# A change to a kernel

A Trainium2 kernel in raw Bass. Each change is traced through the code before it is run; then its result is given, and at the end why.

## The inputs

From the reference program:

~~~python
D_MODEL = 1024
BATCH = 1
SEQ = 256
DEPTH = 4
DEC_BATCH = 8
DEC_SEQ = 1
PAST_LEN = 1024
PAGE_SIZE = 128
N_MIXERS = 3
N_A = (DEPTH + 2) // 3
N_B = (DEPTH + 1) // 3
N_C = DEPTH // 3
EPS = 1e-6
F32 = jnp.float32
M_DINNER = 2 * D_MODEL
M_HEADDIM = 64
M_HEADS = M_DINNER // M_HEADDIM
M_GROUPS = 4
M_DSTATE = 128
M_CONV = 4
M_GN = M_GROUPS * M_DSTATE
M_CONV_DIM = M_DINNER + 2 * M_GN
M_PROJ = M_DINNER + M_CONV_DIM + M_HEADS
M_CHUNK = 128
N_HEADS = 16
HEAD_DIM = D_MODEL // N_HEADS
KV_HEADS = 4
HPG = N_HEADS // KV_HEADS
KV_DIM = KV_HEADS * HEAD_DIM
CMP_BLOCK = 32
CMP_STRIDE = 16
SEL_BLOCK = 64
SEL_TOPK = 16
WINDOW = 512
SEL_QBLK = 32
WIN_QBLK = 128
NSA_PROJ = N_HEADS * HEAD_DIM + 6 * KV_DIM + 3 * N_HEADS
SCALE = HEAD_DIM ** -0.5
REL_BUCKETS = 32
REL_MAX_DIST = 128
H_DK = 128
H_HEADS = D_MODEL // H_DK
H_DV = D_MODEL // H_HEADS
H_CHUNK = 32
MOE_GROUPS = 4
MOE_EPG = 4
MOE_EXPERTS = MOE_GROUPS * MOE_EPG
MOE_TOPK = 2
MOE_FF = 512
~~~

The reference program's inputs, by name, type and shape:

~~~text
x_prompt: float32 [1, 256, 1024]
x_sample: float32 [8, 1, 1024]
state_ssm: float32 [2, 8, 32, 64, 128]
state_conv: float32 [2, 8, 3, 3072]
cache_kv_cmp: float32 [1, 80, 128, 2, 4, 64]
cache_kv_sel: float32 [1, 80, 128, 2, 4, 64]
cache_kv_win: float32 [1, 8, 512, 2, 4, 64]
state_hgrn: float32 [1, 8, 8, 128, 128]
page_table: int32 [8, 8]
norm_g: float32 [4, 2, 1024]
rel_table: float32 [32, 16]
m_w_in: float32 [2, 1024, 5152]
m_conv_w: float32 [2, 4, 3072]
m_conv_b: float32 [2, 3072]
m_dt_bias: float32 [2, 32]
m_a_log: float32 [2, 32]
m_d: float32 [2, 32]
m_norm_g: float32 [2, 2048]
m_w_out: float32 [2, 2048, 1024]
n_w_in: float32 [1, 1024, 2608]
n_q_g: float32 [1, 64]
n_k_g: float32 [1, 3, 64]
n_cmp_pe: float32 [1, 2, 32, 64]
n_cmp_w1: float32 [1, 2, 2048, 64]
n_cmp_w2: float32 [1, 2, 64, 64]
n_w_out: float32 [1, 1024, 1024]
h_w_in: float32 [1, 1024, 4096]
h_lb: float32 [4, 1024]
h_norm_g: float32 [1, 128]
h_w_out: float32 [1, 1024, 1024]
moe_w_rg: float32 [4, 1024, 4]
moe_b_rg: float32 [4, 4]
moe_w_re: float32 [4, 1024, 16]
moe_b_re: float32 [4, 16]
moe_w1: float32 [4, 16, 1024, 512]
moe_w3: float32 [4, 16, 1024, 512]
moe_w2: float32 [4, 16, 512, 1024]
~~~

## The kernel

This version passes the check below. Parts that the changes do not touch are left out, as marked.

~~~python
from contextlib import ExitStack, contextmanager
import numpy as np
import concourse.bass as bass
from concourse import mybir
ALU = mybir.AluOpType
ACT = mybir.ActivationFunctionType
AX = mybir.AxisListType
F32 = mybir.dt.float32
I32 = mybir.dt.int32
U32 = mybir.dt.uint32
D = 1024
LP = 256
NB = 8
T = LP + NB
KT = D // 128
# ... lines 16 to 30 left out
HH = 8
# ... lines 32 to 48 left out
def constants():
# ... lines 50 to 52 left out
    c["ones"] = np.ones((128, 128))
# ... lines 54 to 74 left out
    c["one_of"] = (np.arange(33)[None, :] == 1) * np.ones((128, 1))
# ... lines 76 to 128 left out
        self.bank = [ctx.enter_context(nc.psum_tensor(f"bank{i}", [128, 512], F32)) for i in range(8)]
# ... lines 130 to 160 left out
        self.core = core
# ... lines 162 to 181 left out
def build(nc, I, O):
    with ExitStack() as ctx:
        core = Core(nc, ctx)
        sb, count, bank = core.sb, core.count, core.bank
# ... lines 186 to 201 left out
        ident, ones = cst("ident"), cst("ones")
# ... lines 203 to 256 left out
        def first_norm():
            with ExitStack() as st:
                sq, rs = sb("f_sq", [128, KT, T], ctx=st), sb("f_rs", [128, T], ctx=st)
                with core.block() as block:
# ... lines 261 to 271 left out
                    def _(pe):
                        for c in range(KT):
                            pe.wait_ge(*act_done.at(c + 1))
                            mm = nc.tensor.matmul(bank[0][:, 0:T], ones, sq[:, c], start=(c == 0), stop=(c == KT - 1))
# ... lines 276 to 286 left out
        def route(layer, t, square):
            a = (layer * KT + t) * 20
            nc.tensor.matmul(bank[5][0:32, 0:T], w_rt[:, a:a + 32], uT[:, t], start=(t == 0), stop=(t == KT - 1), skip_group_check=True)
            return nc.tensor.matmul(bank[5][32:33, 0:T], ones[:, 0:1], square, start=(t == 0), stop=(t == KT - 1), skip_group_check=True)
# ... lines 291 to 294 left out
        env = dict(nc=nc, core=core, I=I, O=O, W=W, cst=cst, par=par, xT=xT, uT=uT, eps=eps, w_dt=w_dt, w_gl=w_gl,
                   w_rt=w_rt, scratch=scratch, linker=linker,
                   ident=ident, ones=ones, gain_x=gain_x, route=route,
# ... lines 298 to 316 left out
def ssd_layer(env, count, j, layer):
    (nc, core, I, O, W, cst, par, xT, uT, eps, scratch, linker, ident, ones, w_dt) = (
        env[k] for k in ("nc", "core", "I", "O", "W", "cst", "par", "xT", "uT", "eps", "scratch", "linker", "ident", "ones", "w_dt"))
    bank = core.bank
# ... lines 321 to 362 left out
    with ExitStack() as st:
# ... lines 364 to 398 left out
        with core.block() as block:
# ... lines 400 to 502 left out
            def _(pe):
# ... lines 504 to 598 left out
                def sums(g):
                    pe.wait_ge(*square_done.at(g + 1))
                    for k in range(4):
                        mm = nc.tensor.matmul(bank[7][32 * k:32 * k + 32, 0:T], ones[:, 0:32], zT[:, 4 * g + k], start=(g == 0), stop=(g == NG - 1))
                    if g == NG - 1:
                        mm.then_inc(*sums_made.one())
                def spread_sums():
                    pe.wait_ge(*sums_kept.at(1))
                    nc.tensor.matmul(bank[7][:, 0:T], ones, part[0], start=True, stop=True).then_inc(*sums_spread.one())
# ... lines 608 to 784 left out
            def _(dve):
# ... lines 786 to 886 left out
                for c in range(2):
                    link(nc.vector.tensor_tensor_scan(acT[:, 128 * c:128 * c + 128], ones[0:32], daT[:, 128 * c:128 * c + 128],
# ... lines 889 to 942 left out
def moe(env, layer):
    (nc, core, I, O, W, cst, par, xT, uT, eps, scratch, linker, ident, ones) = (
        env[k] for k in ("nc", "core", "I", "O", "W", "cst", "par", "xT", "uT", "eps", "scratch", "linker", "ident", "ones"))
    count, bank = core.count, core.bank
# ... lines 947 to 951 left out
    with ExitStack() as st:
# ... lines 953 to 1050 left out
        def sum_x(pe, norm, b):
            for c in range(KT):
                pe.wait_ge(*norm["x_squared"].at(c + 1))
                mm = nc.tensor.matmul(bank[b][:, 0:T], ones, x_sq[:, c], start=(c == 0), stop=(c == KT - 1))
# ... lines 1055 to 1069 left out
        with core.block() as block:
# ... lines 1071 to 1223 left out
            def _(pe):
# ... lines 1225 to 1229 left out
                def keep_on(chunks):
                    for k in chunks:
                        nc.tensor.matmul(bank[1][:, 0:T], ones, uT[:, k], start=True, stop=True)
                pe.wait_ge(*mark["group exponents"])
                keep_on(range(0, 3))
                pe.wait_ge(*mark["taken"])
                at = taken[:].rearrange("p t e -> p (t e)")
                nc.tensor.matmul(bank[0][:, 0:(TT + 1) * NE], cst("earlier"), at, start=True, stop=False)
                for d in range(1, TT + 1):
                    mm = nc.tensor.matmul(bank[0][:, d * NE:(TT + 1) * NE], ones, at[:, 0:(TT + 1 - d) * NE], start=False, stop=(d == TT))
                mm.then_inc(*pe_done.one())
                keep_on(range(3, 5))
# ... lines 1242 to 1441 left out
def nsa_layer(env, count):
    (nc, core, I, O, W, cst, par, xT, uT, eps, scratch, linker, ident, ones) = (
        env[k] for k in ("nc", "core", "I", "O", "W", "cst", "par", "xT", "uT", "eps", "scratch", "linker", "ident", "ones"))
    shared, bank = core.count, core.bank
# ... lines 1446 to 1474 left out
    with ExitStack() as layer:
        def sb(name, shape, dt=F32, ctx=layer):
            return core.sb("n_" + name, shape, dt, ctx)
        qT = sb("qT", [128, 8, T])
# ... lines 1479 to 1495 left out
        def normed_tile(j):
            return qT[:, j] if j < 8 else kvT[:, NORMED[j] - 8]
        with ExitStack() as st:
# ... lines 1499 to 1570 left out
            with core.block() as block:
# ... lines 1572 to 1616 left out
                def _(dve):
# ... lines 1618 to 1652 left out
                    def block_queries():
# ... lines 1654 to 1656 left out
                        for p in range(2):
                            for h in range(4):
                                for g2 in range(2):
                                    o = 8 * p + 2 * h + g2
                                    for odd in range(2):
                                        a = 32 * odd + 16 * odd + o
                                        V.tensor_copy(flat[64 * g2:64 * g2 + 64, p, a:a + 64 * 3 + 1:64],
                                                      qT[64 * g2:64 * g2 + 64, 4 * p + h, LP + odd:T:2]).then_inc(*q_blocked.one())
# ... lines 1665 to 1751 left out
                    for t in (1, 0):
                        back = slice(127, None, -1) if t == 0 else slice(255, 127, -1)
                        V.tensor_copy(qR[:, t], qT[:, :, back]).then_inc(*q_turned.one())
# ... lines 1755 to 1800 left out
                def _(pe):
# ... lines 1802 to 1820 left out
                    def tables():
                        pe.wait_ge(*tables_in.at(5))
                        pe.wait_ge(*pe_folded.at(4))
                        for kv in range(2):
                            mm = nc.tensor.matmul(bank[4][0:64, kv:kv + 1], dg[:, kv, 0:64], ones[:, 0:1], start=True, stop=True)
# ... lines 1826 to 1907 left out
                            for b in ORDER:
                                c = 32 * (b // 2)
                                mm = nc.tensor.matmul(bank[5][c:c + 32, 0:64], qblk[:, p, b], kcs[:, p, 64 * b:64 * b + 64],
                                                      start=(b % 2 == 0 and p == 0), stop=(b % 2 == 1 and p == 1), skip_group_check=True)
                        mm.then_inc(*scores_made.one())
                    def turn_gates():
                        pe.wait_ge(*turns_made.at(3))
                        for t in range(2):
                            mm = nc.tensor.transpose(bank[7][:, 128 + 48 * t:176 + 48 * t], gR[:, t], ident[0:48, 0:48])
                        mm.then_inc(*gate_turned.one())
                    def compress_prompt(kv, r0, r1):
                        if kv == 0 and r0 == 0:
                            pe.wait_ge(*w1_in.at(1))
                        for r in range(r0, r1):
                            for g2 in range(2):
                                rows = slice(64 * g2, 64 * g2 + 64)
                                mm = nc.tensor.matmul(bank[4 + 3 * g2][0:64, 32 * kv:32 * kv + 30], w1d[rows, kv, r],
                                                      kvT[rows, 2 * kv:2 * kv + 2, r:r + 16 * 14 + 1:16], start=(r == 0), stop=(r == 31))
                        if r1 == 32:
                            mm.then_inc(*hid_filled.one())
                    def keys_of_prompt():
                        pe.wait_ge(*hid_kept.at(5))
                        nc.tensor.matmul(bank[4][0:64, 0:64], cw2[:, 0], hidp[:, 0].rearrange("p g c -> p (g c)"), start=True, stop=True) \
                            .then_inc(*kk_filled.one())
                    def values_of_prompt():
                        for g in range(4):
                            mm = nc.tensor.matmul(bank[1][0:16, 64 * g:64 * g + 64], hidp[:, 1, g], cw2[:, 1], start=True, stop=True)
                        mm.then_inc(*kk_filled.one())
                    def sum_keys():
                        pe.wait_ge(*kk_done.at(1))
                        nc.tensor.matmul(bank[2][0:64, 0:64], ones64[0:64, 0:64], kk[:, 1], start=True, stop=True).then_inc(*kk_sums.one())
                    def prompt_cmp_scores():
                        pe.wait_ge(*kcp_done.at(4))
                        pe.wait_ge(*q_turned.at(2))
                        for t in range(2):
                            for hd in range(16):
                                p, h, g2 = hd // 8, hd % 8 // 2, hd % 2
                                rows = slice(64 * g2, 64 * g2 + 64)
                                o = 128 * t + 16 * (hd // 2)
                                mm = nc.tensor.matmul(bank[3 * g2][:, o:o + 16], qR[rows, t, 4 * p + h], kcp[rows, p], start=True, stop=True)
                        mm.then_inc(*c_filled.one())
                    def turn_prompt_cmp():
                        pe.wait_ge(*mark["cmp weights"])
                        for t in range(2):
                            for g in range(4):
                                mm = nc.tensor.matmul(bank[1 + t][:, 128 * g:128 * g + 128], p32[:, t, g].rearrange("p h c -> p (h c)"), turn[:],
                                                      start=True, stop=True)
                            mm.then_inc(*c_turned.one())
                    def weights():
                        turn_gates()
                        compress_prompt(0, 0, 32)
                        pe.wait_ge(*mark["pc"])
                        nc.tensor.transpose(bank[5][:, 0:128], pc[:].rearrange("p a b -> p (a b)"), ident)
                        nc.tensor.transpose(bank[5][:, 128:256], pcg[:].rearrange("p a b -> p (a b)"), ident).then_inc(*soft_pe.one())
                        pe.wait_ge(*mark["pcT"])
                        nc.tensor.matmul(bank[6][:, 0:NSEL], pcT[0:64, 0], cst("overlap")[0:64], start=True, stop=True).then_inc(*soft_pe.one())
                        pe.wait_ge(*mark["imp of heads"])
                        nc.tensor.matmul(bank[6][:, 32:32 + NSEL], cst("same_group"), imp[:, 0], start=True, stop=True).then_inc(*soft_pe.one())
                        compress_prompt(1, 0, 32)
                        pe.wait_ge(*mark["win weights"])
                        for k in range(4):
                            mm = nc.tensor.transpose(bank[2][:, 128 * k:128 * k + 128], sw[:, 128 * k:128 * k + 128], ident)
                        mm.then_inc(*soft_pe.one())
                        pe.wait_ge(*mark["sel weights"])
                        for k in range(2):
                            mm = nc.tensor.matmul(bank[3][0:8, 128 * k:128 * k + 128], cst("of_seq"), dg[:, k], start=True, stop=True)
                        mm.then_inc(*soft_pe.one())
                        for k in range(8):
                            mm = nc.tensor.transpose(bank[k // 4][:, 128 * (k % 4):128 * (k % 4) + 128], ss[:, 128 * k:128 * k + 128], ident)
                        mm.then_inc(*soft_pe.one())
                    def values(n):
                        four = range(n, n + 4)
                        for u in four:
                            pe.wait_ge(part_in[u % 8].sem, part_in[u % 8].start + 16 * landed[u])
                        win = of_window(n)
                        keys, k0 = (4, 8) if win else (8, 0)
                        for k in range(keys):
                            for u in four:
                                b, i = seq_of(u), u % NB
                                mm = nc.tensor.matmul(bank[4 + i // 4][32 * (i % 4):32 * (i % 4) + 16, 0:256], pT[:, k0 + k, 16 * b:16 * b + 16],
# ... lines 1988 to 1993 stand in the diff
                        for p in range(2):
                            mm = nc.tensor.matmul(bank[6 + p][:, 16 * b:16 * b + 16], orow[:, i, 128 * p:128 * p + 128], ident[0:16, 0:16],
                                                  start=False, stop=(i == NB - 1), skip_group_check=True)
                        if i == NB - 1:
                            mm.then_inc(*out_turned.one())
                    done = 0
                    for t in range(TILES + 1):
                        tile(t)
                        if done < len(NORMED) and NORMED[done] + 2 <= t:
                            sum_head(done)
                            done += 1
                    assert done == len(NORMED)
                    pe.wait_ge(*tile_taken.at(TILES + 1))
                    compress(0)
                    tables()
                    pe.wait_ge(*tables_kept.at(2))
                    pe.wait_ge(*strip_kept.at(1))
                    pe.wait_ge(*root_inv.at(2))
                    pe.wait_ge(*tables_kept.at(5))
                    for b in range(1, NB):
                        compress(b)
                        for j in range(3 * b - 3, min(3 * b, len(NORMED))):
                            spread_root(j)
                    pe.wait_ge(*normed.at(len(NORMED)))
                    pe.wait_ge(*hidden.at(2 * NB - 2))
                    scores(0)
                    second_layer()
                    kc_sum()
                    scores(4)
                    kc_spread_root()
                    for n in range(NB, 2 * NB, 4):
                        scores(n)
                    cmp_scores()
                    weights()
                    keys_of_prompt()
                    pe.wait_ge(*mark["new weights"])
                    kw = dict(stop=False, skip_group_check=True)
                    for p in range(2):
                        for br in range(2):
                            nc.tensor.matmul(bank[6 + p][:, 0:128], vnew[:, br, p], pn[:, br], start=(br == 0), **kw)
                        for q in range(4):
                            nc.tensor.matmul(bank[6 + p][:, 32 * q:32 * q + 32], vcs[:, q, 128 * p:128 * p + 128], pcT[:, 1, 32 * q:32 * q + 32],
                                             start=False, **kw)
                    sum_keys()
                    pe.wait_ge(*mark["turned"])
# ... lines 2039 to 2047 stand in the diff
                    for i in range(4, NB):
                        turn_rows(i)
                @block.scalar
                def _(act):
                    def take(t):
                        act.wait_ge(*tile_filled.at(t + 1))
                        m = t - 1
                        if t and m % 2 and m // 2 < used_slots - 2:
                            act.sem_inc(*W.free[(first + m // 2) % SLOTS].one())
                        if t == 0:
                            nc.scalar.activation(glT[:], bank[0][0:48, 0:T], ACT.Sigmoid).then_inc(*tile_taken.one())
                            return
                        dst = qT[:, m] if m < 8 else kvT[:, m - 8]
                        if m in NORMED:
                            j = NORMED.index(m)
                            if j >= 2:
                                act.wait_ge(*sums_made.at(j - 1))
                            nc.scalar.activation(sq[:, j % 2], bank[t % 4][:, 0:T], ACT.Square).then_inc(*squared.one())
                        nc.scalar.copy(dst, bank[t % 4][:, 0:T]).then_inc(*tile_taken.one())
                    def half(k):
                        b, kv = k // 2, k % 2
                        act.wait_ge(*cmp_filled.at(k + 1))
                        if k >= 2:
                            act.wait_ge(*hidden.at(k - 1))
                        nc.scalar.copy(half0[:, kv], bank[2 * (b % 2) + kv][0:64, 0:256].rearrange("p (g c) -> p g c", g=4)).then_inc(*half_kept.one())
                        act.wait_ge(*hidden.at(k + 1))
                        h = hid[:, kv, :, b, 0:NCMP]
                        nc.scalar.activation(h, h, ACT.Silu, bias=pebias[:, kv:kv + 1]).then_inc(*hid_done.one())
                    for t in range(TILES + 1):
                        take(t)
                    act.wait_ge(*sums_made.at(len(NORMED)))
                    act.wait_ge(*root_inv.at(1))
                    nc.scalar.activation(rsT[0:16], bank[5][0:16, 0:T], ACT.Sqrt, bias=eps[0:16, 1:2], scale=1.0).then_inc(*rooted.one())
                    nc.scalar.activation(rsT[32:40], bank[5][32:40, 0:T], ACT.Sqrt, bias=eps[32:40, 0:1], scale=1 / 64).then_inc(*rooted.one())
                    act.wait_ge(*tables_kept.at(1))
                    for k in range(2 * NB):
                        half(k)
                    for g in range(4):
                        act.wait_ge(*kc_made.at(g + 1))
                        nc.scalar.copy(kc[:, g], bank[(2, 4, 6, 7)[g]][0:64, :])
                        nc.scalar.activation(kc_sq[:, g], bank[(2, 4, 6, 7)[g]][0:64, :], ACT.Square).then_inc(*kc_squared.one())
                    act.wait_ge(*kc_sums.at(1))
                    nc.scalar.activation(kcr[:], bank[6][0:4, :], ACT.Sqrt, bias=eps[0:4, 0:1], scale=1 / 64).then_inc(*kc_root.one())
                    act.wait_ge(*mark["cmp max"])
                    nc.scalar.activation(pc[:, 0, 0:NCMP], pc[:, 0, 0:NCMP], ACT.Exp, bias=st_[:, 0:1], accum_out=st_[:, 3:4]).then_inc(*soft_act.one())
                    act.wait_ge(*mark["win max"])
                    nc.scalar.activation(sw, sw, ACT.Exp, bias=st_[:, 2:3], accum_out=st_[:, 7:8]).then_inc(*soft_act.one())
                    act.wait_ge(*mark["sel max"])
                    nc.scalar.activation(ss, ss, ACT.Exp, bias=st_[:, 1:2], accum_out=st_[:, 9:10]).then_inc(*soft_act.one())
                    act.wait_ge(*zeroed.at(1))
                    act.wait_ge(*hid_filled.at(2))
                    for kv in range(2):
                        for g2 in range(2):
                            nc.scalar.activation(hidp[:, kv, g2:4:2, 0:NCMPP],
                                                 bank[4 + 3 * g2][0:64, 32 * kv:32 * kv + 30].rearrange("p (a c) -> p a c", a=2),
                                                 ACT.Silu, bias=pebias[:, kv:kv + 1]).then_inc(*hid_kept.one())
                    act.wait_ge(*gate_turned.at(1))
                    nc.scalar.copy(gate[:].rearrange("p t c -> p (t c)"), bank[7][:, 128:224]).then_inc(*hid_kept.one())
                    act.wait_ge(*kk_filled.at(1))
                    nc.scalar.copy(kk[:, 0], bank[4][0:64, 0:64])
                    nc.scalar.activation(kk[:, 1], bank[4][0:64, 0:64], ACT.Square).then_inc(*kk_done.one())
                    act.wait_ge(*kk_sums.at(1))
                    nc.scalar.activation(kk[:, 2], bank[2][0:64, 0:64], ACT.Sqrt, bias=eps[0:64, 0:1], scale=1 / 64).then_inc(*kk_root.one())
                    act.wait_ge(*mark["shifted"])
                    nc.scalar.activation(sc, sc, ACT.Exp).then_inc(*c_exped.one())
                    for t in range(2):
                        act.wait_ge(*c_turned.at(t + 1))
                        nc.scalar.copy(p32T[:, t].rearrange("p g q -> p (g q)"), bank[1 + t][:]).then_inc(*c_kept.one())
            W.used += used_slots
        UNITS = [(t, p, br) for t, p in ((1, 0), (1, 1), (0, 0), (0, 1)) for br in range(2)]
        n = len(UNITS)
        m = 2 * n
        uses = ["vT0", "vT1"] + [f"P{u}{x}" for u in range(m) for x in range(UNITS[u // 2][0] + 1)]
        use_no = {name: q for q, name in enumerate(uses)}
        RING = 3
        s_filled, added, exped, factored = count("s_filled"), count("added"), count("exped"), count("factored")
        filled, read, valued, out_kept = count("filled"), count("read"), count("valued"), count("out_kept")
        def spare_bank(name):
            return bank[4 + use_no[name] % RING]
        def last_turn(u):
# ... lines 2128 to 2335 left out
def hgrn_layer(env, count, layer):
    (nc, core, I, O, W, cst, par, xT, uT, eps, scratch, linker, ident, ones) = (
        env[k] for k in ("nc", "core", "I", "O", "W", "cst", "par", "xT", "uT", "eps", "scratch", "linker", "ident", "ones"))
    bank = core.bank
# ... lines 2340 to 2365 left out
    with ExitStack() as st:
        def sb(name, shape, dt=F32):
            return core.sb("h_" + name, shape, dt, st)
        qT, fT, vT, gT = (sb(n, [128, HH, T]) for n in ("qT", "fT", "vT", "gT"))
# ... lines 2370 to 2382 left out
        oT, sq = qT, vT
# ... lines 2384 to 2390 left out
        with core.block() as block:
# ... lines 2392 to 2438 left out
            def _(pe):
# ... lines 2440 to 2466 left out
                def attend(j):
# ... lines 2468 to 2472 left out
                    for h in (2 * j, 2 * j + 1):
                        for t in range(2):
                            tl = slice(128 * t, 128 * t + 128)
                            o = 256 * (h % 2) + 128 * t
                            mm = nc.tensor.matmul(bank[7][:, o:o + 128], ke[:, h, tl], qT[:, h, tl], start=True, stop=True)
# ... lines 2478 to 2494 left out
                def rows(j):
# ... lines 2496 to 2501 left out
                    for h in (2 * j, 2 * j + 1):
                        o = LP * (h % 2)
                        for t in range(2):
                            nc.tensor.matmul(b[:, o + 128 * t:o + 128 * t + 128], vn[:, t, 128 * h:128 * h + 128], att[:, h, t],
                                             start=True, stop=False, skip_group_check=True)
                            for c in range(max(4 * t, 1), 4 * t + 4):
                                mm = nc.tensor.matmul(b[:, o + HC * c:o + HC * c + HC], states[:, c - 1, h], qT[:, h, HC * c:HC * c + HC],
                                                      start=False, stop=True, skip_group_check=True)
                    mm.then_inc(*o_made.one())
                def read_states(half):
# ... lines 2512 to 2514 left out
                    for h in range(HH):
                        for r in range(4):
                            b = 4 * half + r
                            mm = nc.tensor.matmul(bank[5 + h // 4][32 * r:32 * r + 32, 128 * (h % 4):128 * (h % 4) + 128],
                                                  qT[:, h, LP + b:LP + b + 1].to_broadcast([128, 32]), state_of(b)[:, h], start=True, stop=True)
# ... lines 2520 to 2609 left out
            def _(act):
                def take(p):
# ... lines 2612 to 2614 left out
                    dst, f = ((fT, ACT.Sigmoid), (vT, ACT.Copy), (qT, ACT.Silu), (gT, ACT.Silu))[p // 8]
# ... lines 2616 to 2709 left out
            def _(dve):
                link = linker(dve, gate_dve)
                def decay_q(h):
# ... lines 2713 to 2715 left out
                    V.tensor_tensor(qT[:, h, 0:LP], qT[:, h, 0:LP], ex[:, h], ALU.mult).then_inc(*q_decayed.one())
# ... lines 2717 to 2900 left out
    I = {k: nc.dram_tensor("in_" + k, a.shape, mybir.dt.from_np(a.dtype), kind="ExternalInput").ap() for k, a in arrays.items()}
# ... lines 2902 to 2905 left out
~~~

## The check

Each version is built for the chip and then run in the instruction-level simulator with its race detector on. The run must end, and the outputs must be finite and agree with the reference within bounds. A version can fail by a data race, a semaphore race, a deadlock, NaN or inf, wrong values, a read of memory that it has not written, or a refusal by the build. The simulator fills memory that was never written with NaN and refuses most reads of bytes that still belong to an earlier tile. The race detector takes semaphore waits and drains, with what follows from them, as order. Queue order serves between TensorE's matmuls and transposes, except in the row-tile case below; on another engine it does not order a compute instruction's write after an earlier compute instruction's read, whatever the distance. It also counts as data races, when nothing orders them, two engines on one PSUM bank and 32-partition quadrant, reads included; two matmuls from different row tiles of one tiling mode into one bank and quadrant; and two Pool instructions in which different Q7 cores both read or both write the same 16 partitions, the cores being counted from each operand's start partition. A wait on an engine's compute instruction covers its earlier compute instructions. Most reads of SBUF or PSUM bytes last written under another tensor's name are refused, padding included.

## Change 1, to the kernel above

~~~diff
--- before.py
+++ after.py
@@ -1988,6 +1988,9 @@
                                                       part(u)[:, k], start=(not win and k == 0), stop=(win and k == keys - 1), skip_group_check=True)
                                 if k == keys - 1:
                                     mm.then_inc(*part_used.one())
+                    def keep_on(n):
+                        for k in range(n):
+                            nc.tensor.matmul(bank[3][:, 0:T], ones, qT[:, k % KT], start=True, stop=True)
                     def turn_rows(i):
                         pe.wait_ge(*rows_kept.at(i + 1))
                         b = ORDER[i]
@@ -2039,9 +2042,11 @@
                     values_of_prompt()
                     values(2 * NB)
                     prompt_cmp_scores()
+                    keep_on(12)
                     values(2 * NB + 4)
                     values(3 * NB)
                     turn_prompt_cmp()
+                    keep_on(5)
                     values(3 * NB + 4)
                     for i in range(4):
                         turn_rows(i)
~~~

### Trace

1. Hunk one, after the tail of `values`, defines `keep_on(n)`. It issues `n` matmuls into `bank[3][:, 0:T]`, stationary `ones`, moving `qT[:, k % KT]`, each with `start=True, stop=True`, with no wait and no increment. Hunk two calls `keep_on(12)` between `prompt_cmp_scores()` and `values(2 * NB + 4)`. It also calls `keep_on(5)` between `turn_prompt_cmp()` and `values(3 * NB + 4)`. No semaphore, shape or allocation changes.

2. Are the operands legal? `ones` is 128 by 128 and is unpacked from `env` in `nsa_layer`. `qT` is `[128, 8, T]` in F32, so `qT[:, k % KT]` is 128 by 264. The output is 264 fp32 columns, 1056 bytes, inside one 2 KiB bank of 512 columns. KT = 1024 // 128 = 8, so k = 0, 5, 11 select tiles 0, 5, 3, all in range. TensorE reads SBUF and writes PSUM. Nothing for the build to refuse.

3. Is `qT` written in full before the read? `take(t)` copies `bank[t % 4][:, 0:T]` into `qT[:, m]` for m = 0 to 7, all 128 partitions and 264 columns. Before the added calls PE passes `tile_taken.at(TILES + 1)` and `normed.at(len(NORMED))`. The bytes exist under the name `qT`, and the added access only reads them. Whether an omitted line rewrites `qT` later in this block is not printed.

4. What does bank 3 hold at the first call? `prompt_cmp_scores` writes `bank[3 * g2][:, o:o + 16]` with `o = 128 * t + 16 * (hd // 2)`. For t = 0, hd = 0 it is bank 0, columns 0 to 15; for hd = 1 it is bank 3, columns 0 to 15. For t = 0, hd = 9 it is bank 3, columns 64 to 79. For t = 1, hd = 15 it is bank 3, columns 240 to 255. So bank 3 columns 0 to 255 carry the odd heads' scores on all 128 partitions, and the last matmul raises `c_filled`.

5. Who takes those scores? GpSimd and DMA have no route to PSUM, and PE cannot read it. ScalarE's printed list never waits on `c_filled`; it resumes at `mark["shifted"]` with `activation(sc, sc, ACT.Exp)`. The evacuation therefore stands in omitted lines, most plausibly in the `_(dve)` stream, gated by `c_filled`. The scores matter downstream: `sc` is exponentiated, and `turn_prompt_cmp` later waits for `mark["cmp weights"]`.

6. Does anything hold `keep_on(12)` behind that evacuation? The PE order is last score matmul with `mm.then_inc(*c_filled.one())`, then k = 0 of `keep_on`, with no instruction between them. k = 0 clears and overwrites columns 0 to 263 in all four quadrants; k = 5 and k = 11 repeat it. The preceding waits, `kcp_done.at(4)` and `q_turned.at(2)`, concern inputs of the score matmuls and precede the scores themselves, so they cannot cover a read of the scores. The next PE wait is on `part_in` in `values(2 * NB + 4)`, after the twelve writes.

7. Could the reader be ordered before the write in some other way? The reader needs `c_filled`, raised only by the last score matmul. From that point reader and filler matmuls run on separate engines with no edge. The Trainium skill's PSUM page states that two engines on one bank and quadrant at once collide, and asks for semaphore guarding by bank and quadrant. Besides the conflict, the write replaces unread scores with column sums of `qT`. The suspicion leads to a failure.

8. Does `keep_on(5)` have the same gap? It follows `turn_prompt_cmp`, which waits for `mark["cmp weights"]`; weights made from the scores imply bank 3 was read. The turned products lie in `bank[1 + t]`, banks 1 and 2, `values` accumulates in banks 4 and 5, and `turn_rows` accumulates into `bank[6 + p]`. No overlap with bank 3 is visible, so this call looks ordered.

9. Deadlock or semaphore race: the added lines neither wait nor increment, so every count stays as it was. NaN: sums of 128 finite values stay finite.

10. Ranking: the unordered overwrite of bank 3 by `keep_on(12)` against the evacuation of the prompt scores exists on every schedule, and the race detector meets it before outputs are compared. Wrong scores would be only its consequence. The forecast is a data race on PSUM bank 3.

Verdict before the run: it fails with a data race (chance of passing: 4 in 100).

### Result

The version failed with a data race.

~~~text
PsumBankConflict: PSUM bank conflict (core 0): DVE READ(bank3) and the earlier PE WRITE(bank3) both use PSUM bank 3, partitions 0-31, and nothing orders them: the earlier instruction is PE instruction #2057 and engine DVE is only synchronized with PE instructions through #2048.
Prior Instruction I-7826 :  PE Matmult out=[dt.float32@bank3_set:[[512, 128], [1, 264]]] in=[dt.float32@n_qT_set:[[2112, 128], [1, 264]], dt.float32@consts_set+128:[[1438, 128], [1, 128]]] start_tensor_calc=True stop_tensor_calc=True tile_size=(128, 128) tile_position=(0, 0) 
Current Instruction I-6954 : DVE TensorTensor out=[dt.float32@n_sq_set+16:[[528, 128], [32, 8], [1, 7]]] in=[dt.float32@bank3_set:[[512, 128], [16, 8], [1, 7]], dt.float32@ring_set+415:[[12288, 128], [512, 8], [16, 7]]] op=AluOpType.add  update:S[own_8]++1
~~~

## Trying a fix

Step 6 found this. DVE is synchronized through PE #2048, the last score matmul; #2057, nine later, is `keep_on(12)` at k = 8, `qT` tile 0. DVE's TensorTensor still reads bank 3. The first call needs a bank without a pending reader: bank 2.

~~~diff
--- before.py
+++ after.py
@@ -1989,7 +1989,7 @@
                                 if k == keys - 1:
                                     mm.then_inc(*part_used.one())
-                    def keep_on(n):
+                    def keep_on(n, b):
                         for k in range(n):
-                            nc.tensor.matmul(bank[3][:, 0:T], ones, qT[:, k % KT], start=True, stop=True)
+                            nc.tensor.matmul(bank[b][:, 0:T], ones, qT[:, k % KT], start=True, stop=True)
                     def turn_rows(i):
                         pe.wait_ge(*rows_kept.at(i + 1))
@@ -2043,9 +2043,9 @@
                     values(2 * NB)
                     prompt_cmp_scores()
-                    keep_on(12)
+                    keep_on(12, 2)
                     values(2 * NB + 4)
                     values(3 * NB)
                     turn_prompt_cmp()
-                    keep_on(5)
+                    keep_on(5, 3)
                     values(3 * NB + 4)
                     for i in range(4):
~~~

Bank 2 last held the key sums; ScalarE's Sqrt reads them, and `kcp_done.at(4)`, passed before the scores, likely follows that read. `turn_prompt_cmp` later overwrites bank 2 with `start=True`, on the same queue. The second call stays on bank 3, behind `mark["cmp weights"]`. No count or wait changes, so no new deadlock arises. The remaining risk is a left-out reader of bank 2 or a later reader of bank 3. Chance of passing: 88 in 100.

The patched version passed the check.

The run confirms that nothing conflicts with the twelve fillers on bank 2, or with the five on bank 3; the patched version was not run on a chip. The patch cures the fault and adds no wait: all seventeen fillers stay at their places. That `kcp_done.at(4)` follows ScalarE's read of bank 2 remains a guess at left-out lines. A PE wait for `mark["shifted"]` before `keep_on(12)` would likely serve too, provided that the left-out DVE lines reach that mark without needing later PE work.

## Why change 1 failed

The deciding rule is in the Trainium skill's PSUM page and in the check: two engines that use one bank and quadrant need an order between them, reads included.

Before the change, `c_filled` protected the read, and the printed lines put no PE write to bank 3 directly behind the scores.

A chip can be harmed too: where the two accesses meet, the page gives `PSUM_COLLISION` and wrong reads, and unread scores may be overwritten (not run).

The trace in hindsight. The forecast was right, and step 6 decided it. Step 5 placed the evacuation in the left-out DVE lines, "most plausibly"; the message confirms a DVE add reading bank 3. Step 8's judgement that `keep_on(5)` is ordered leans on the left-out producer of `mark["cmp weights"]`; the patched version leaves that call on bank 3 and passes, which bears it out. Step 3's doubt about an unseen rewrite of `qT` is settled only as far as the patched version still reads `qT` in both calls and passes.

To carry over. When filler matmuls are added behind a producing matmul, check that every access by another engine to the filler's target PSUM bank and quadrants is ordered before or after them, and that data still needed there is read before them; a semaphore raised by the producer orders the reader after it but does not hold back later PE writes.
